# A change to a kernel

A Trainium2 kernel in Tile for eight cores. Each change is traced through the code before it is run; then its result is given, and at the end why.

## The inputs

From the reference program:

~~~python
D_MODEL = 2048
BATCH = 1
SEQ = 256
DEPTH = 1
CHUNK = 64
Q_BLOCK = 128
ROPE_THETA = 10000.0
EPS = 1e-6
DA_HEADS = 8
DA_HEAD_DIM = 128
DA_V_DIM = 2 * DA_HEAD_DIM
DA_QK_WIDTH = DA_HEADS * 2 * DA_HEAD_DIM
DA_WIDTH = DA_HEADS * DA_V_DIM
RW_HEAD_DIM = 64
RW_HEADS = D_MODEL // RW_HEAD_DIM
RW_WIDTH = RW_HEADS * RW_HEAD_DIM
RW_DECAY_RANK = max(32, int(round(math.sqrt(D_MODEL) * 1.8 / 32)) * 32)
RW_AAA_RANK = max(32, int(round(math.sqrt(D_MODEL) * 1.8 / 32)) * 32)
RW_GATE_RANK = max(32, int(round(0.6 * D_MODEL ** 0.8 / 32)) * 32)
RW_GN_EPS = 1e-5 * RW_HEAD_DIM
RW_TOTAL = 3 * RW_WIDTH + RW_DECAY_RANK + RW_AAA_RANK + RW_GATE_RANK
D_FF = -(-8 * D_MODEL // (3 * 256)) * 256
OFF_DA_Q = 0
OFF_DA_K = OFF_DA_Q + DA_QK_WIDTH
OFF_DA_V = OFF_DA_K + DA_QK_WIDTH
OFF_RW = OFF_DA_V + DA_WIDTH
OFF_GATE = OFF_RW + RW_TOTAL
N_IN = OFF_GATE + 2 * D_MODEL
kernel_name = "hybrid_diffattn_rwkv7_gated_block"
~~~

The reference program's inputs, by name, type and shape, before any split over the cores:

~~~text
x: bfloat16 [1, 256, 2048]
w_in: bfloat16 [1, 2048, 16832]
b_gate: bfloat16 [1, 4096]
g_mix_pre: bfloat16 [1, 2048]
g_mix_post: bfloat16 [1, 2048]
g_ffn_pre: bfloat16 [1, 2048]
g_ffn_post: bfloat16 [1, 2048]
da_lambda_q: bfloat16 [1, 2, 128]
da_lambda_k: bfloat16 [1, 2, 128]
da_subln_g: bfloat16 [1, 256]
rw_mu: bfloat16 [1, 6592]
rw_w0: bfloat16 [1, 2048]
rw_w_up: bfloat16 [1, 96, 2048]
rw_a0: bfloat16 [1, 2048]
rw_a_up: bfloat16 [1, 96, 2048]
rw_g_up: bfloat16 [1, 256, 2048]
rw_k_k: bfloat16 [1, 2048]
rw_k_a: bfloat16 [1, 2048]
rw_r_k: bfloat16 [1, 32, 64]
rw_ln_w: bfloat16 [1, 2048]
rw_ln_b: bfloat16 [1, 2048]
w_branch_a: bfloat16 [1, 2048, 2048]
w_branch_b: bfloat16 [1, 2048, 2048]
w_out: bfloat16 [1, 2048, 2048]
w_ffn_in: bfloat16 [1, 2048, 11264]
w_ffn_out: bfloat16 [1, 5632, 2048]
~~~

## The kernel

This version passes the check below. Parts that the changes do not touch are left out, as marked.

~~~python
import math
import numpy as np
import ml_dtypes
import concourse.bass as bass
from concourse import mybir
from contextlib import ExitStack
ACT = mybir.ActivationFunctionType
ALU = mybir.AluOpType
AX = mybir.AxisListType
BF = mybir.dt.bfloat16
F32 = mybir.dt.float32
ALL8 = ("core_a", "core_b", "hbm")
def input_shard_spec():
    c3 = (None, None, ALL8)
    c2 = (None, ALL8)
    return {
        "w_branch_a": c3, "w_branch_b": c3, "w_out": (None, ALL8, None), "w_ffn_out": c3,
        "rw_w_up": c3, "rw_a_up": c3, "rw_g_up": c3,
        "rw_w0": c2, "rw_a0": c2, "rw_k_k": c2, "rw_k_a": c2,
        "rw_r_k": (None, ALL8, None), "rw_ln_w": c2, "rw_ln_b": c2,
        "g_ffn_post": c2,
    }
# ... lines 23 to 49 left out
def kernel(tc, ins, outs):
    nc = tc.nc
    V, S, G, PE, SY = nc.vector, nc.scalar, nc.gpsimd, nc.tensor, nc.sync
    out = outs[0]
    mm = PE.matmul
    P = 128
    with tc.sbuf_pool(name="cst", bufs=1) as cp, \
# ... lines 57 to 61 left out
        def acc_tile(name):
            return pacc.tile([P, 2, 256], F32, name=name, tag="acc")
        def rw_tile(name, shape=(P, 512), dt=F32):
            return prw.tile(list(shape), dt, name=name, tag="rw")
        def at_tile(name, shape=(P, 512), dt=F32):
            return pat.tile(list(shape), dt, name=name, tag="at")
# ... lines 68 to 72 left out
        xt = p1.tile([P, 2, 2048], BF, name="xt", tag="big")
        LOW = ap.tile([P, 8, 256], BF, name="LOW", tag="LOW")
        cont = ap.tile([P, 4096], BF, name="cont", tag="cont")
# ... lines 76 to 79 left out
        OA = ap.tile([P, 2, 8, 256], BF, name="OA", tag="OA")
        NW = 8
        def wtile(name):
            return wp.tile([P, 16, 256], BF, name=name, tag="w", bufs=NW)
        data, offs = _consts()
        cst_d = nc.inline_tensor(data, name="cst_tab")
        cst = cp.tile([P, data.shape[1]], BF, name="cst")
        def C(n):
            o, w = offs[n]
            return cst[:, o:o + w]
        pra = p1.tile([16, 128], BF, name="pra")
        prm = p1.tile([P, 128], BF, name="prm")
        prm2 = p1.tile([36, 128], BF, name="prm2")
        pT2 = cp.tile([P, 36], F32, name="pT2")
        onesb = cp.tile([P, 128], BF, name="onesb")
# ... lines 95 to 100 left out
        S.dma_start(out=cst[:, 0:128], in_=cst_d[:, 0:128])
# ... lines 102 to 105 left out
        W = ins["w_in"][0].rearrange("(k p) c -> p k c", p=P)
        wlow = ap.tile([P, 16, 128], BF, name="wlow", tag="wl")
        for i in range(2):
            SY.dma_start(out=wlow[:, i * 8:i * 8 + 8, :], in_=W[:, i * 8:i * 8 + 8, bass.ds(pid * 56 + 12288, 128)])
        def load_w_dyn(name, off, pieces=2):
            t = wtile(name)
            n = 16 // pieces
            for i in range(pieces):
                SY.dma_start(out=t[:, i * n:(i + 1) * n, :],
                             in_=W[:, i * n:(i + 1) * n, bass.ds(pid * 256 + off, 256)])
            return t
        def vrow(r, apv, n):
            G.dma_start(out=prm[r:r + n, :], in_=apv.rearrange("(r c) -> r c", c=128))
        for j, o in ((48, 0), (50, 2048), (52, 4096)):
            SY.dma_start(out=prm[j:j + 2, :], in_=ins["rw_mu"][0, bass.ds(pid * 256 + o, 256)].rearrange("(r c) -> r c", c=128))
        SY.dma_start(out=prm[72:73, 0:56], in_=ins["rw_mu"][0, bass.ds(pid * 56 + 6144, 56)].rearrange("(r c) -> r c", r=1))
# ... lines 122 to 135 left out
        SY.dma_start(out=wup[0:56, 0, :], in_=wu[0:56, :])
        SY.dma_start(out=wup[0:40, 1, :], in_=wu[56:96, :])
        SY.dma_start(out=aup[40:56, 0, :], in_=au[0:16, :])
        SY.dma_start(out=aup[0:56, 1, :], in_=au[16:72, :])
        SY.dma_start(out=aup[0:24, 2, :], in_=au[72:96, :])
        SY.dma_start(out=cst[:, 128:768], in_=cst_d[:, 128:768])
        eye = C("eye")
        onesf = cp.tile([P, 128], F32, name="onesf")
        V.memset(onesf[:], 1.0)
        kcon = cp.tile([P, 4], F32, name="kcon")
# ... lines 146 to 149 left out
        mhalf = cp.tile([P, 16], F32, name="mhalf")
# ... lines 151 to 153 left out
        if True:
            sem_i = [0]
            def bcast(dst, src, pattern, acquire):
                s = cc.sems[sem_i[0]]
                sem_i[0] += 1
                inc = cc.remote_dma_broadcast_einops(dst, src, remote_sem=s, repeat=pattern)
                cc.wait_inc(s, inc, acquire=[acquire])
            man = ExitStack()
            man.enter_context(tc.manual_schedule(engines={mybir.EngineType.PE, mybir.EngineType.Activation, mybir.EngineType.DVE}))
            xg = p1.tile([P, 16, 256], BF, name="xg", tag="xg")
            gmT = cp.tile([P, 16], F32, name="gmT")
            S.preload_act_table_set("natural_log_exp_and_others")
            warm = at_tile("warm")
            def spin(n):
                for _ in range(n):
                    mm(warm[:, 0:128], onesb[:], onesb[:], start=True, stop=True)
            spin(22)
            pT = cp.tile([P, 128], F32, name="pT")
            def pv(j):
                return pT[:, j:j + 1]
            ss = cp.tile([P, 2], F32, name="ss")
            ss4 = cp.tile([P, 2, 4], F32, name="ss4")
            rstd = cp.tile([P, 2], F32, name="rstd")
            tsrc = {}
            KB = (0, 1, 2, 3)
            KO = [kb * 4 + i for kb in KB for i in range(4)]
# ... lines 180 to 182 left out
            for i, kb in enumerate(KB):
# ... lines 184 to 189 left out
                for t in range(2):
                    junk = p1.tile([P, 1024], BF, name="junk", tag="junk")
# ... lines 192 to 202 left out
            dg = cp.tile([P, 2, 128], F32, name="dg", tag="dg")
            def proj(ps, w, c0, lo=0, hi=16):
                for i in range(lo, hi):
                    k = KO[i]
                    mm(ps, w[:, k, c0:c0 + 128], xg[:, k, :], start=i == 0, stop=i == 15)
# ... lines 208 to 216 left out
            dp = cp.tile([P, 32], F32, name="dp")
# ... lines 218 to 221 left out
            rbc = cp.tile([P, 256], F32, name="rbc")
            V.tensor_copy(rbc[:], rps[:])
            def dv(j):
                return dp[:, j:j + 1]
            def shift_mix(dst, ps, mu, om, n=P, pm=None):
                pb = tp.tile([P, 258], BF, name="pb", bufs=3)
                pm = pm or tp.tile([P, 256], BF, name="pm", bufs=3)
                G.memset(pb[:, 1:2], 0.0)
                V.tensor_tensor(pb[:, 2:258], ps, rbc[:], ALU.mult)
                V.tensor_scalar(pm[:], pb[:, 1:257], mu, None, ALU.mult)
                return V.scalar_tensor_tensor(dst, pb[0:n, 2:258], om[0:n], pm[0:n, :], ALU.mult, ALU.add)
            lowx = ap.tile([64, 256], BF, name="lowx")
            shift_mix(lowx[:], lps[:], pv(72), dv(6), 64, cp.tile([P, 256], BF, name="pml", tag="gpost"))
            bcast(LOW[0:64], lowx[:], "R p f -> S p R f", LOW[:])
            gpost = cp.tile([P, 256], BF, name="gpost", tag="gpost")
# ... lines 237 to 240 left out
            lam_t = p1a.tile([P, 4, 128], BF, name="lam_t")
# ... lines 242 to 247 left out
            xow = ap.tile([32, 2048], BF, name="xow", tag="wl")
# ... lines 249 to 253 left out
            def load_w_st(name, src):
                t = wtile(name)
                sv = src.rearrange("(k p) c -> p k c", p=P)
                for i in range(2):
                    SY.dma_start(out=t[:, i * 8:(i + 1) * 8, :], in_=sv[:, i * 8:(i + 1) * 8, :])
                return t
# ... lines 260 to 266 left out
            FI = ins["w_ffn_in"][0].rearrange("(k p) c -> p k c", p=P)
# ... lines 268 to 281 left out
            rx = p1.tile([P, 2, 256], BF, name="rx")
            kx = p1.tile([P, 2, 256], BF, name="kx")
            vx = p1.tile([P, 2, 256], BF, name="vx")
            thl = p1a.tile([P, 2, 256], BF, name="thl")
            kk = p1a.tile([P, 512], BF, name="kk", tag="kk")
            sq = p1.tile([P, 512], BF, name="sq", tag="sq")
# ... lines 288 to 296 left out
            thw = p1a.tile([P, 512], F32, name="thw", tag="thw")
            tha = p1a.tile([P, 512], BF, name="tha", tag="tha")
# ... lines 299 to 318 left out
            nn = p1.tile([P, 512], F32, name="nn", tag="nn")
# ... lines 320 to 323 left out
            L = p1a.tile([P, 512], F32, name="L", tag="L")
# ... lines 325 to 327 left out
            rn = p1a.tile([P, 512], BF, name="rn", tag="rn")
            Gp = p1.tile([P, 512], BF, name="Gp", tag="Gp")
            Gm = p1.tile([P, 512], BF, name="Gm")
            Gx = p1.tile([P, 512], BF, name="Gx", tag="Gx")
            GC = cp.tile([P, 8], F32, name="GC")
# ... lines 333 to 338 left out
            pr = p1.tile([P, 1024], BF, name="pr", tag="junk")[:, 0:516].rearrange("p (a b) -> p a b", a=2)
            def evac_r(f, a):
                G.memset(pr[:, f, 1:2], 0.0)
                V.tensor_tensor(pr[:, f, 2:258], a[:, 0, :], rbc[:], ALU.mult)
            Kz = p1.tile([P, 2, 512], BF, name="Kz")
            Bz = p1.tile([P, 2, 512], BF, name="Bz")
            G.memset(Bz[:], 0.0)
            G.memset(Kz[:], 0.0)
            an = p1a.tile([P, 512], BF, name="an")
            G.tensor_scalar(an[:], tha[:], -0.5, -0.5, ALU.mult, ALU.add)
            ak = p1a.tile([P, 512], BF, name="ak")
# ... lines 350 to 357 left out
            AR = p1.tile([P, 4, 2, 128], BF, name="AR")
            def v4(t):
                return t[:].rearrange("p (a b) -> p a b", b=128)
# ... lines 361 to 372 left out
            ABK = p1.tile([P, 8, 4, 128], BF, name="ABK", tag="big")
            ABs, AKs, ABr, AKr = ([ABK[:, 2 * j + T] for T in range(2)] for j in range(4))
            Wc = p1.tile([P, 2, 4, 64], BF, name="Wc", tag="Gp")
            Uu = p1.tile([P, 2, 4, 64], BF, name="Uu", tag="Gx")
            Vz = p1.tile([P, 2, 2, 2, 128], BF, name="Vz")
            G.memset(Vz[:], 0.0)
            Khz = p1.tile([P, 2, 2, 2, 128], BF, name="Khz")
            Bhz = p1.tile([P, 2, 2, 2, 128], BF, name="Bhz")
            G.memset(Khz[:], 0.0)
            G.memset(Bhz[:], 0.0)
            Vu = p1.tile([P, 2, 2, 128], BF, name="Vu")
            Z01 = [tp.tile([P, 4, 128], BF, name=f"Z{T}") for T in range(2)]
            scale = 128 ** -0.5
            cr = p1.tile([P, 256], BF, name="cr")
            sr = p1.tile([P, 256], BF, name="sr")
            vt = p1.tile([P, 2, 256], BF, name="vt")
            ros = [p1.tile([P, 2, 256], BF, name=f"ro{i}") for i in range(2)]
            qr, kr = ros
            gate = [ap.tile([P, 2, 256], BF, name=f"gate{i}") for i in range(2)]
            late = []
            def gate_act():
                while late:
                    dst, gp = late.pop(0)
                    S.activation(gp[:], gp[:], ACT.Exp, scale=-1.0)
                    S.activation(gp[:], gp[:], ACT.Ln, bias=onesf[:, 0:1])
                    S.activation(dst, gp[:], ACT.Exp, scale=-1.0)
            def fillgen():
                for i, w in enumerate((wq, wkk)):
# ... lines 401 to 411 left out
                    rb = tp.tile([P, 2, 256], BF, name="rb", bufs=1)
                    qb = tp.tile([P, 2, 256], BF, name="qb", bufs=1)
# ... lines 414 to 427 left out
                for T in range(2):
                    ts = slice(T * 128, T * 128 + 128)
                    for i, w in enumerate((wga, wgb)):
                        for f in range(2):
# ... lines 432 to 436 left out
                            gp = p1.tile([P, 128], F32, name=f"gp{T}{i}{f}", tag=f"gp{i}{f}")
# ... lines 438 to 442 left out
            done = [0]
            def fill(n):
                for _ in range(n):
                    if next(fg, 0) == 0:
                        break
                    done[0] += 1
            def fill_to(n):
                fill(n - done[0])
            def amat(dst, Xz, T, part, mask):
                ps = rw_tile("amps", (P, 4, 128))
                for f in range(2):
                    for p in range(2):
                        o = f * 256 + T * 128
                        mm(ps[:, f * 2 + p, :], Xz[:, p, o:o + 128], AR[:, f * 2 + T, part, :], start=True, stop=True)
                V.tensor_tensor(dst, ps[:], mask, ALU.mult)
            def chunk_solve(T):
# ... lines 459 to 464 left out
                XX = tp.tile([P, 4, 128], BF, name=f"XX{T}")
# ... lines 466 to 469 left out
                Z = Z01[T]
                yield
                XT = ABs[T]
                def av():
                    ps = rw_tile("avps", (P, 4, 64))
                    for f in range(2):
                        for p in range(2):
                            mm(ps[:, f * 2 + p, :], AKs[T][:, f * 2 + p, :], Vu[:, T, f, p * 64:p * 64 + 64], start=True, stop=True)
                    S.copy(Z[:, :, 64:128], ps[:])
# ... lines 479 to 481 left out
                def sqx(X, XT, lev):
                    nxt = nx = None
                    if lev < 5:
# ... lines 485 to 487 left out
                        nxt = tp.tile([P, 4, 128], BF, name=f"XT{T}")
                        S.copy(nxt[:], xtp[:])
                        if lev < 4:
# ... lines 491 to 493 left out
                            nx = tp.tile([P, 4, 128], BF, name=f"XX{T}")
                            S.copy(nx[:], xp[:])
                    return nxt, nx
                def addz(XT, Z, lev):
                    zps = rw_tile("zps", (P, 4, 128))
                    for h in range(4):
                        mm(zps[:, h, :], XT[:, h, :], Z[:, h, :], start=True, stop=True)
                    if lev < 5:
                        zn = tp.tile([P, 4, 128], BF, name=f"Z{T}")
                        V.tensor_tensor(zn[:], zps[:], Z[:], ALU.add)
                        return zn
                    V.tensor_tensor(Wc[:, T], zps[:, :, 0:64], Z[:, :, 0:64], ALU.add)
                    V.tensor_tensor(Uu[:, T], zps[:, :, 64:128], Z[:, :, 64:128], ALU.add)
                lev0 = 0
                if T == 0:
# ... lines 509 to 516 left out
                    Z = addz(XT, Z, 0)
                    yield
                    Z = addz(XT1, Z, 1)
                    yield
                    XT, XX = XT2, XX2_
                    lev0 = 2
                for lev in range(lev0, 6):
                    nxt, nx = sqx(XX, XT, lev)
                    Z = addz(XT, Z, lev)
                    XT, XX = nxt, nx
                    yield
            def rparts(T):
                for dst, Xz in ((AKr[T], Kz), (ABr[T], Bz)):
                    amat(dst, Xz, T, 1, mask_ui)
            xoT = cp.tile([P, 2, 16, 16], BF, name="xoT")
            xog = cp.tile([P, 2, 16, 16], BF, name="xog", tag="rbx")
            gpp = cp.tile([P, 16], F32, name="gpp")
            ll = cp.tile([P, 2, 128], F32, name="ll", tag="dg")
            l2 = cp.tile([P, 2], F32, name="l2")
            lam = cp.tile([P, 1], F32, name="lam")
            oaT = ap.tile([P, 2, 2, 128], BF, name="oaT")
# ... lines 538 to 556 left out
            def softmax(t):
# ... lines 558 to 562 left out
                nb = tp.tile([P, 2], F32, name="nb")
                V.tensor_reduce(nb[:], sps[:, :, 0:nk], AX.X, ALU.max, negate=True)
                V.tensor_scalar(nb[:], nb[:], scale, None, ALU.mult)
                pe = tp.tile([P, 2, 256], F32, name="pe", bufs=1)
                sm = tp.tile([P, 2], F32, name="sm")
# ... lines 568 to 572 left out
                pd = tp.tile([P, 256], BF, name="pd")
# ... lines 574 to 577 left out
                pdT = tp.tile([P, 2, 128], BF, name="pdT")
# ... lines 579 to 585 left out
                so = tp.tile([P, 1], F32, name="so")
                rs = tp.tile([P, 1], F32, name="rs")
                oj = tp.tile([P, 256], BF, name="oj", bufs=1)
# ... lines 589 to 591 left out
                on = tp.tile([P, 256], BF, name="on", bufs=1)
# ... lines 593 to 601 left out
            Gh = p1.tile([P, 512], BF, name="Gh")
            Kh = p1.tile([P, 512], BF, name="Kh", tag="Kh")
            Bh = p1.tile([P, 512], BF, name="Bh", tag="Bh")
            gT = p1.tile([P, 512], BF, name="gT")
            rkr = p1.tile([P, 512], BF, name="rkr")
            DG = p1.tile([P, 3, 2, 128], BF, name="DG")
            Gmm = p1.tile([P, 3, 2, 128], BF, name="Gmm")
            M1 = p1.tile([P, 3, 2, 128], BF, name="M1")
            def hats():
                V.tensor_tensor(Gh[:].rearrange("p (c t) -> p c t", t=64), Gm[:].rearrange("p (c t) -> p c t", t=64),
                                GC[:].unsqueeze(2).broadcast_to([P, 8, 64]), ALU.mult)
                V.tensor_tensor(Bh[:], kb_[:], Gh[:], ALU.mult)
                V.tensor_tensor(Kh[:], kp[:], Gh[:], ALU.mult)
            def hatz(src, dst):
                tps = rw_tile("tps", (P, 4, 128), BF)
                for T in range(2):
                    for f in range(2):
                        o = f * 256 + T * 128
                        PE.transpose(tps[:, T * 2 + f, :], src[:, o:o + 128], eye)
                for q in range(2):
                    sl = slice(64 * q, 64 * q + 64)
                    S.copy(dst[sl, q].rearrange("p a b c -> p (a b) c"), tps[sl])
            def lowgate():
                zg = at_tile("zg", (P, 2, 256))
                for f in range(2):
                    for s in range(5):
                        mm(zg[:, f, :], gup[:, s, f * 128:(f + 1) * 128], sgl[:, s, :], start=s == 0, stop=s == 4)
                S.copy(gT[:], zg[:].rearrange("p a b -> p (a b)"))
            def bonus():
                bv = p1a.tile([P, 512], BF, name="bv", tag="kk")
                bps = at_tile("bps")
                mm(bps[:], C("bd"), rkr[:], start=True, stop=True)
                V.tensor_tensor(bv[:], bps[:], vx[:].rearrange("p a b -> p (a b)"), ALU.mult)
                for f in range(2):
                    sl = slice(f * 256, f * 256 + 256)
                    V.scalar_tensor_tensor(bv[:, sl], bv[:, sl], pv(66 + f), gT[:, sl], ALU.add, ALU.mult)
                for f in range(2):
                    sl = slice(f * 256, f * 256 + 256)
                    V.tensor_scalar(gT[:, sl], gT[:, sl], pv(64 + f), None, ALU.mult)
                return bv
            ARv = AR[:].rearrange("p (f t) a b -> p t f a b", f=2)
            ST = [None, Gmm[:, 0]]
            def chunk_state(c):
                T, q = c // 2, c % 2
                ps = rw_tile("gps", (P, 2, 128))
                for f in range(2):
                    mm(ps[:, f, :], Khz[:, q, T, f, :], Vu[:, T, f, :], start=True, stop=False)
                    mm(ps[:, f, :], Bhz[:, q, T, f, :], Uu[:, T, 2 * f:2 * f + 2, :].rearrange("p a b -> p (a b)"), start=False, stop=True)
                V.tensor_tensor(Gmm[:, c], ps[:], mask_bd, ALU.mult)
                if c:
                    ps = rw_tile("mps", (P, 2, 128))
                    for f in range(2):
                        mm(ps[:, f, :], Wc[:, T, 2 * f:2 * f + 2, :].rearrange("p a b -> p (a b)"), Bhz[:, q, T, f, :], start=True, stop=False)
                        mm(ps[:, f, :], eye, DG[:, c, f, :], start=False, stop=True)
                    V.tensor_tensor(M1[:, c], ps[:], mask_bd, ALU.mult)
            def chain(c):
                ps = rw_tile("sps", (P, 2, 128))
                for f in range(2):
                    mm(ps[:, f, :], eye, Gmm[:, c, f, :], start=True, stop=False)
                    mm(ps[:, f, :], M1[:, c, f, :], ST[c][:, f, :], start=False, stop=True)
                sn = p1.tile([P, 2, 128], BF, name=f"S{c + 1}")
                V.tensor_copy(sn[:], ps[:])
                ST.append(sn[:])
            def pad(T):
                for dz, du in ((Wz2, Wc), (Uz2, Uu)):
                    dzf = dz[:, T].rearrange("p (f c) i -> p f (c i)", f=2)
                    duf = du[:, T].rearrange("p (f c) i -> p f c i", f=2)
                    S.copy(dzf[:, :, 0:64], duf[:, :, 0, :])
                    S.copy(dzf[:, :, 192:256], duf[:, :, 1, :])
            def rhat(T):
                ps = rw_tile("rhps", (P, 2, 128))
                for f in range(2):
                    for p in range(2):
                        mm(ps[:, f, :], Wz2[:, T, 2 * f + p, :], ABr[T][:, 2 * f + p, :], start=p == 0, stop=p == 1)
                V.tensor_tensor(Rh[:, T], ps[:], ARv[:, T, :, 1, :], ALU.add)
            vlt = p1.tile([P, 2, 2, 128], F32, name="vlt", tag="nn")
            ysqt = p1.tile([P, 2, 2, 128], BF, name="ysqt", tag="sq")
            def y_out(T):
# ... lines 680 to 699 left out
                rg = p1.tile([P, 2, 128], BF, name=f"rg{T}")
                S.activation(rg[:], vl, ACT.Exp, scale=-0.5)
                V.tensor_tensor(rg[:], rg[:], glv[:, T], ALU.mult)
                ob = ap.tile([P, 2, 128], BF, name=f"ob{T}")
# ... lines 704 to 707 left out
            mA = ap.tile([P, 2, 2, 128], BF, name="mA")
            m2 = ap.tile([P, 2, 2, 128], BF, name="m2")
            def branch_a(T, f):
                ts = slice(T * 128, T * 128 + 128)
                a = rw_tile(f"bra{T}{f}", (P, 2, 256))
                for k in range(16):
                    mm(a[:, 0, 0:128], wba[:, k, f * 128:f * 128 + 128], OA[:, T, k // 2, (k % 2) * 128:(k % 2) * 128 + 128], start=k == 0, stop=k == 15)
                V.tensor_tensor(mA[:, T, f, :], gate[0][:, f, ts], a[:, 0, 0:128], ALU.mult)
            def branch_b(T, only=None):
                ts = slice(T * 128, T * 128 + 128)
                for f in (range(2) if only is None else (only,)):
                    a = rw_tile(f"brb{T}{f}", (P, 2, 256))
                    for k in range(16):
                        mm(a[:, 0, 0:128], wbb[:, k, f * 128:f * 128 + 128], OB[:, T, k // 2, (k % 2) * 128:(k % 2) * 128 + 128], start=k == 0, stop=k == 15)
                    mB = tp.tile([P, 128], F32, name="mB", bufs=1)
                    V.tensor_tensor(mB[:], gate[1][:, f, ts], a[:, 0, 0:128], ALU.mult)
                    V.tensor_tensor(m2[:, T, f, :], mA[:, T, f, :], mB[:], ALU.add)
            def mix(T, SRC):
                for j in range(4):
                    a = acc_tile(f"mix{T}{j}") if j % 2 == 1 else rw_tile(f"mix{T}{j}", (P, 2, 256))
                    av = a[:].rearrange("p a b -> p (a b)").rearrange("p (f t) -> p f t", t=128)
                    for f in range(4):
                        ft = j * 4 + f
                        for k in range(2):
                            mm(av[:, f, :], wo[:, k, ft * 128:(ft + 1) * 128], m2[:, T, k, :], start=k == 0, stop=k == 1)
                    dst = SRC[:, :, 4 * j:4 * j + 4, :].rearrange("p s f t -> p f s t")
                    src = av.rearrange("p f (s t) -> p f s t", t=16)
                    if j % 2 == 1:
                        V.tensor_copy(dst, src)
                    else:
                        S.copy(dst, src)
                sm_ = cc.sems[sem_i[0]]
                sem_i[0] += 1
                inc = cc.remote_dma_broadcast_einops(RX[T][:], SRC.rearrange("p s f t -> p s (f t)"),
                                                     remote_sem=sm_, rearrange="R p S f -> S p R f")
                cc.wait_inc(sm_, inc, acquire=[RX[T][:]])
            def rs16(st, name, T):
                ln = cp.tile([P, 16], F32, name=name + "l", tag="rsl")
                r_ = cp.tile([P, 16], F32, name=name)
                S.activation(ln[:], st[:], ACT.Ln, scale=1.0 / 2048, bias=kcon[:, 1:2])
                S.activation(r_[:], ln[:], ACT.Exp, scale=-0.5)
                return r_
            x1s = [None, None]
            def norm(T):
                mg, sq1, hg, sq2 = nbuf(T)
                ms = rw_tile(f"ms{T}", (P, 16, 16))
                for r in range(8):
                    mm(ms[:].rearrange("p a b -> p (a b)"), eye, RX[T][:, r, :], start=r == 0, stop=r == 7)
                S.activation(sq1, ms[:], ACT.Square)
                V.tensor_tensor(sq2, ms[:], gpp[:].unsqueeze(2).broadcast_to([P, 16, 16]), ALU.mult)
                V.tensor_tensor(mg, ms[:], pT2[:, 0:16].unsqueeze(2).broadcast_to([P, 16, 16]), ALU.mult)
                yield
                st1 = at_tile(f"st1{T}", (P, 16))
                for f in range(16):
                    mm(st1[:], onesb[:], sq1[:, f, :], start=f == 0, stop=f == 15)
                r1 = rs16(st1, f"r1{T}", T)
                x1 = ap.tile([P, 16, 16], BF, name=f"x1{T}")
                r1x = r1[:].unsqueeze(1).broadcast_to([P, 16, 16])
                V.tensor_tensor(hg, sq2, r1x, ALU.mult)
                V.tensor_tensor(hg, hg, xog[:, T], ALU.add)
                bcast(H2[:, T], hg.rearrange("p a b -> p (a b)"), "R p f -> S p R f", H2[:, T])
                V.tensor_tensor(mg, mg, r1x, ALU.mult)
                V.tensor_tensor(x1[:], mg, xoT[:, T], ALU.add)
                S.activation(sq2, x1[:], ACT.Square)
                x1s[T] = x1
                yield
                st2 = at_tile(f"st2{T}", (P, 16))
                for f in range(16):
                    mm(st2[:], onesb[:], sq2[:, f, :], start=f == 0, stop=f == 15)
                r2o = rs16(st2, f"r2o{T}", T)
                bcast(R2[:, T], r2o[:], "R p f -> S p R f", R2[:, T])
                yield
            def vmix():
                for T in range(2):
                    S.copy(Z01[T][:, :, 0:64], tps[:, 2 * T:2 * T + 2, :].rearrange("p a (b c) -> p (a b) c", b=2))
                vps = at_tile("vps", (P, 4, 128))
                for T in range(2):
                    for f in range(2):
                        mm(vps[:, T * 2 + f, :], vx[:, f, T * 128:(T + 1) * 128], C("cen"), start=True, stop=True)
                S.copy(Vu[:].rearrange("p a b c -> p (a b) c"), vps[:])
# ... lines 788 to 790 left out
            for T in range(2):
                for f in range(2):
                    PE.transpose(tps[:, T * 2 + f, :], AR[:, f * 2 + T, 0, :], eye)
            g0, g1 = chunk_solve(0), chunk_solve(1)
            next(g0)
            next(g0)
# ... lines 797 to 806 left out
            vx_ = shift_mix(vx[:, 1, :], a21[:, 0, :], pv(53), dv(5))
            man.close()
            man.enter_context(tc.manual_schedule(engines={mybir.EngineType.PE, mybir.EngineType.Activation}))
            Vzf = Vz[:].rearrange("p a b c d -> p (a b) (c d)")
            Vuf = Vu[:].rearrange("p a b c -> p (a b) c")
            fill(12)
            next(g0)
            G.tensor_copy(Vzf[:, :, 0:64], Vuf[:, :, 0:64])
            G.tensor_copy(Vzf[:, :, 192:256], Vuf[:, :, 64:128])
            Uz2 = p1a.tile([P, 2, 4, 128], BF, name="Uz2", tag="L")
            Wz2 = p1a.tile([P, 2, 4, 128], BF, name="Wz2", tag="thw")
            G.memset(Uz2[:], 0.0)
            G.memset(Wz2[:], 0.0)
            for c in (1, 2):
                for f in range(2):
                    G.tensor_scalar(DG[:, c, f, :], eye, GC[:, f * 4 + c:f * 4 + c + 1], None, ALU.mult)
            fill(6)
            next(g0)
            with tc.issue_after((vx_).ins):
                for f in range(2):
                    pm = tp.tile([P, 256], BF, name="pm", bufs=3)
                    V.tensor_scalar(pm[:], pr[:, f, 1:257], pv(48 + f), None, ALU.mult)
                    V.scalar_tensor_tensor(rx[:, f, :], pr[:, f, 2:258], dv(f), pm[:], ALU.mult, ALU.add)
                V.tensor_scalar(sgl[:], sgl[:], 0.5, 0.5, ALU.mult, ALU.add)
                hats()
                V.tensor_tensor(AR[:, :, 1, :], rx[:].rearrange("p f (t b) -> p (f t) b", b=128), v4(Gp), ALU.mult)
            next(g1)
            next(g0)
            fill(6)
            next(g0)
            next(g1)
            lowgate()
            next(g0)
            rparts(0)
            next(g1)
            fill(6)
            next(g0)
            hatz(Kh, Khz)
            hatz(Bh, Bhz)
            lam_own()
            Rh = p1.tile([P, 2, 2, 128], BF, name="Rh", tag="Kh")
            colA.close()
            OB = ap.tile([P, 2, 8, 256], BF, name="OB", tag="cont")
            H2 = ap.tile([P, 2, 8, 256], BF, name="H2")
            R2 = ap.tile([P, 2, 8, 16], F32, name="R2")
            RX = [ap.tile([P, 8, 256], BF, name="RX0", tag="LOW"), ap.tile([P, 8, 256], BF, name="RX1", tag="wl")]
            x1d = [nc.dram_tensor(f"x1_all{T}", [128, 2048], BF) for T in range(2)]
            colO = ExitStack()
            cc = colO.enter_context(tc.collective(replica_groups=[list(range(8))], shared_outs=[
                OA[:], OB[:], RX[0][:], RX[1][:], H2[:], R2[:]], sems=10))
            sem_i[0] = 0
            pad(0)
            s0, s1 = softmax(0), softmax(1)
            fill(8)
            next(g1)
            rhat(0)
            chunk_state(0)
# ... lines 864 to 867 left out
            prv = bv[:].rearrange("p (f t b) -> p t f b", f=2, b=128)
            y0, y1 = y_out(0), y_out(1)
            fill(8)
            next(y0)
            next(g1)
            fill(8)
            next(y0)
            fill(6)
            next(g1)
            next(s0)
            fill(8)
            chunk_state(1)
            next(s0)
            next(g1)
            fill(8)
            next(s0)
            next(s1)
            fill(10)
            chain(1)
            next(s1)
            next(s0)
            next(g1)
            fill(16)
            rparts(1)
            next(s1)
            next(s0)
            fill(16)
            next(s1)
            pad(1)
            fill(16)
            next(s1)
            gate_act()
            fill_to(160)
            rhat(1)
            chunk_state(2)
            gate_act()
            chain(2)
            branch_a(0, 0)
            next(y1)
            branch_a(0, 1)
            next(y1)
            branch_b(0)
            SRC0 = p1.tile([P, 16, 256], BF, name="SRC0", tag="big")
            def nbuf(T):
                if T == 0:
                    return [SRC0[:, 8 + i, :].rearrange("p (a b) -> p a b", a=16) for i in range(4)]
                return [p2.tile([P, 16, 16], BF, name=f"nb{i}")[:] for i in range(4)]
            fill(10)
            mix(0, SRC0[:, 0:8, :].rearrange("p s (f t) -> p s f t", t=16))
            n0, n1 = norm(0), norm(1)
            fill_to(192)
            gate_act()
            fill_to(212)
            gate_act()
            next(n0)
            fill(100)
            next(n0)
            gate_act()
            branch_a(1, 0)
            branch_a(1, 1)
            ph1.close()
            p2 = ph2.enter_context(tc.sbuf_pool(name="ph2", bufs=1, reuse_waits="tile"))
            tp = ph2.enter_context(tc.sbuf_pool(name="tp2", bufs=2, reuse_waits="tile"))
            SRC1 = p2.tile([P, 8, 16, 16], BF, name="SRC1")
            F1 = [p2.tile([P, 8, 4, 128], BF, name=f"F1{T}") for T in range(2)]
            F2 = [p2.tile([P, 8, 128], BF, name=f"F2{T}") for T in range(2)]
            F3 = [p2.tile([P, 9, 128], BF, name=f"F3{T}") for T in range(2)]
            Y = [p2.tile([P, 8, 258], BF, name=f"Y{t}") for t in range(2)]
            shared = [F1[0][:], F1[1][:], F2[0][:], F2[1][:], F3[0][:], F3[1][:], Y[0][:], Y[1][:], x1d[0][:, :], x1d[1][:, :]]
            w45 = []
            for gu_ in range(2):
                t = wtile(f"w45{gu_}")
                for h in range(2):
                    SY.dma_start(out=t[:, h * 8:h * 8 + 8, :],
                                 in_=FI[:, h * 8:h * 8 + 8, bass.ds(pid * 704 + 5632 * gu_ + 448, 256)])
                w45.append(t)
            w5 = p2.tile([P, 16, 2, 64], BF, name="w5")
            FO = ins["w_ffn_out"][0].rearrange("(r c) n -> r c n", c=704)
            wfo = []
            for i, t0 in enumerate((0, 2)):
                t = wtile(f"wfo{i}")
                for r in range(8):
                    SY.dma_start(out=t[:, 2 * r:2 * r + 2, :],
                                 in_=FO[r, t0 * 128:(t0 + 2) * 128, :].rearrange("(t p) n -> p t n", p=P))
                wfo.append(t)
            t = wtile("wfo2")
            SY.dma_start(out=t[:, 0:8, :], in_=FO[:, 512:640, :].rearrange("r p n -> p r n"))
            FOh = FO[:, 640:704, :].rearrange("(i two) p n -> two p i n", two=2)
            for two in range(2):
                SY.dma_start(out=t[two * 64:two * 64 + 64, 8:12, :], in_=FOh[two])
            wfo.append(t)
            X1 = p2.tile([P, 2, 2048], BF, name="X1")
            def x1_out(T):
                x1t = p2.tile([16, 2048], BF, name=f"x1t{T}")
                for h in range(2):
                    xps = at_tile(f"x1ps{T}{h}", (16, 8, 128), BF)
                    for f in range(8):
                        PE.transpose(xps[:, f, :], x1s[T][:, h * 8 + f, :], eye)
                    V.tensor_copy(x1t[:, h * 1024:(h + 1) * 1024], xps[:].rearrange("p a b -> p (a b)"))
                bcast(x1d[T][:, :], x1t[:], "R p f -> S (R p) f", x1d[T][:, :])
                SY.dma_start(out=X1[:, T, :], in_=x1d[T][:, :])
            def dstage():
                colO.close()
                c_ = ph2.enter_context(tc.collective(replica_groups=[list(range(8))], shared_outs=shared, sems=10))
                sem_i[0] = 0
                return c_
            def glu(dst, gps, ups, r2g, r2u, n, shape):
                g = tp.tile([P, 256], F32, name="gg")
                sg = tp.tile([P, 256], BF, name="gs")
                u = tp.tile([P, 256], BF, name="uu")
                def v(t):
                    w = t[0:n, 0:shape * 128]
                    return w if shape == 1 else w.rearrange("p (a b) -> p a b", b=128)
                V.tensor_tensor(v(g), gps, r2g, ALU.mult)
                ls = S.activation(v(sg), v(g), ACT.Silu)
                V.tensor_tensor(v(u), ups, r2u, ALU.mult)
                V.tensor_tensor(dst, v(sg), v(u), ALU.mult)
                return ls
            def lg(i, gu_, k):
                if i < 4:
                    return wfi[i // 2][gu_][:, k, (i % 2) * 128:(i % 2) * 128 + 128]
                return w45[gu_][:, k, 64:192]
            def v16(ps):
                return ps.rearrange("p (a b) -> p a b", b=16)
            fo = [[p2.tile([P, 4, 128], BF, name=f"fo0{T}"), p2.tile([P, 128], BF, name=f"fo1{T}"), p2.tile([64, 128], BF, name=f"fo2{T}")] for T in range(2)]
            h2s = [H2[:, T].rearrange("p r (f t) -> p r f t", t=16) for T in range(2)]
            r2s = [R2[:, T].rearrange("p a b -> p (a b)") for T in range(2)]
            def ff_in(T, b):
                h2 = h2s[T]
                r2x = r2s[T].unsqueeze(1).broadcast_to([P, 2, 128])
                a = rw_tile(f"ff{T}{b}", (P, 2, 256))
                av = a[:].rearrange("p j (i t) -> p j i t", t=128)
                for i in range(2):
                    for j in range(2):
                        for k in range(16):
                            mm(v16(av[:, j, i, :]), lg(2 * b + i, j, k), h2[:, :, k, :], start=k == 0, stop=k == 15)
                    yield
                glu(fo[T][0][:, 2 * b:2 * b + 2, :], av[:, 0], av[:, 1], r2x, r2x, P, 2)
                yield
            def ff_z(T):
                h2, r2 = h2s[T], r2s[T]
                a = rw_tile(f"ffz{T}", (P, 2, 256))
                for j in range(2):
                    for k in range(16):
                        mm(v16(a[:, j, 0:128]), lg(4, j, k), h2[:, :, k, :], start=k == 0, stop=k == 15)
                for k in range(16):
                    mm(v16(a[:, 0, 128:256]), w5[:, k].rearrange("p a b -> p (a b)"), h2[:, :, k, :], start=k == 0, stop=k == 15)
                glu(fo[T][1][:], a[:, 0, 0:128], a[:, 1, 0:128], r2, r2, P, 1)
                return glu(fo[T][2][:], a[0:64, 0, 128:256], a[64:128, 0, 128:256], r2[0:64], r2[64:128], 64, 1)
            def f_ag1(T):
                bcast(F1[T][:].rearrange("p r t f -> p r (t f)"), fo[T][0][:].rearrange("p t f -> p (t f)"), "R p f -> S p R f", F1[T][:])
            def f_ag2(T):
                bcast(F2[T][:], fo[T][1][:], "R p f -> S p R f", F2[T][:])
                sm_ = cc.sems[sem_i[0]]
                sem_i[0] += 1
                inc = cc.remote_dma_broadcast_einops(F3[T][0:64, 1:9, :], fo[T][2][:], remote_sem=sm_, repeat="R p f -> S p R f")
                inc += cc.remote_dma_broadcast_einops(F3[T][64:128, 0:8, :], fo[T][2][:], remote_sem=sm_, repeat="R p f -> S p R f")
                cc.wait_inc(sm_, inc, acquire=[F3[T][:]])
            branch_b(1, 0)
            branch_b(1, 1)
            mix(1, SRC1[:])
            next(n0)
            def run(T, b, mid=None, late=None):
                g = ff_in(T, b)
                next(g)
                if mid:
                    next(mid)
                next(g)
                if late:
                    next(late)
                next(g)
            man.close()
            man.enter_context(tc.manual_schedule(engines={mybir.EngineType.PE, mybir.EngineType.Activation, mybir.EngineType.DVE}))
            ga, gb = ff_in(0, 0), ff_in(0, 1)
            next(ga)
            next(ga)
            next(n1)
            next(gb)
            next(n1)
            next(gb)
            next(n1)
            pre18 = S.preload_act_table_set("silu_and_others")
            for gu_ in range(2):
                S.copy(w5[:, :, gu_, :], w45[gu_][:, :, 192:256])
            next(ga)
            next(gb)
            cc = dstage()
            f_ag1(0)
# ... lines 1056 to 1063 left out
            f_ag2(1)
            man.close()
            man.enter_context(tc.manual_schedule(engines={mybir.EngineType.PE, mybir.EngineType.Activation,
                                                          mybir.EngineType.DVE, mybir.EngineType.Pool}))
            def ffn_out(t):
                steps = []
                for r in range(8):
                    for i in range(4):
                        steps.append((F1[t][:, r, i, :], wfo[i // 2][:, 2 * r + i % 2, :]))
                for r in range(8):
                    steps.append((F2[t][:, r, :], wfo[2][:, r, :]))
                for i in range(4):
                    steps.append((F3[t][:, 2 * i + 1, :], wfo[2][:, 8 + i, :]))
                n = len(steps)
                yg = p2.tile([P, 258], BF, name=f"yg{t}")
                yj = tp.tile([P, 256], BF, name="yj")
                ysum = tp.tile([P, 2], F32, name="ysum")
                nh = 1 + t
                w = 256 // nh
                for h in range(nh):
                    cs = slice(h * w, h * w + w)
                    yp = (acc_tile(f"yo{t}")[:, 0, 0:w] if h == 0 else rw_tile(f"yo{t}{h}")[:, 0:w])
                    for i, (f_, w_) in enumerate(steps):
                        mm(yp, f_, w_[:, cs], start=i == 0, stop=i == n - 1)
                    S.activation(yj[:, cs], yp, ACT.Square, accum_out=ysum[:, h:h + 1])
                    V.tensor_tensor(yg[:, cs], yp, gpost[:, cs], ALU.mult)
                if nh == 2:
                    V.tensor_tensor(ysum[:, 0:1], ysum[:, 0:1], ysum[:, 1:2], ALU.add)
                V.tensor_copy(yg[:, 256:257], ysum[:, 0:1])
                V.tensor_tensor(yg[:, 257:258], ysum[:, 0:1], yg[:, 256:257], ALU.subtract)
                sm_ = cc.sems[sem_i[0]]
                sem_i[0] += 1
                inc = cc.remote_dma_broadcast_einops(Y[t][:], yg[:], remote_sem=sm_, repeat="R p f -> S p R f")
                if t == 1:
                    G.dma_start(out=out[0, 0:128, :], in_=ot0[0][:].rearrange("p a b -> p (a b)"))
                cc.wait_inc(sm_, inc, acquire=[Y[t][:]])
            ot0 = []
            def final(t):
                sst = tp.tile([P, 1], F32, name="sst")
                V.tensor_reduce(sst[:], Y[t][:, :, 256:258], AX.XY, ALU.add)
                rr_ = tp.tile([P, 1], F32, name="rr_")
                S.activation(rr_[:], sst[:], ACT.Ln, scale=1.0 / 2048, bias=kcon[:, 1:2])
                S.activation(rr_[:], rr_[:], ACT.Exp, scale=-0.5)
                ot = p2.tile([P, 8, 256], BF, name=f"ot{t}")
                X1v = X1[:, t].rearrange("p (r c) -> p r c", r=8)
                for q in range(2, 4):
                    qs = slice(q * 2, q * 2 + 2)
                    S.activation(ot[:, qs], Y[t][:, qs, 0:256], ACT.Copy, scale=rr_[:])
                for q in range(4):
                    qs = slice(q * 2, q * 2 + 2)
                    if q < 2:
                        V.tensor_scalar(ot[:, qs], Y[t][:, qs, 0:256], rr_[:], None, ALU.mult)
                    V.tensor_tensor(ot[:, qs], ot[:, qs], X1v[:, qs], ALU.add)
                    if t:
                        (S if q == 1 else SY).dma_start(out=out[0, 128:256, q * 512:(q + 1) * 512], in_=ot[:, qs].rearrange("p a b -> p (a b)"))
                ot0.append(ot)
            with tc.issue_after((ls).ins):
# ... lines 1121 to 1124 left out
            final(1)
            man.close()
            ph2.close()
~~~

## The check

Each version is built for the chip and then run in the instruction-level simulator with its race detector on. The run must end, and the outputs must be finite and agree with the reference within bounds. A version can fail by a data race, a semaphore race, a deadlock, NaN or inf, wrong values, a read of memory that it has not written, or a refusal by the build. The simulator fills memory that was never written with NaN and refuses most reads of bytes that still belong to an earlier tile. Tile gives a tile its slot at its first write; tiles of one tag take their slots in the order in which the code first writes them, while other ready work may be reordered; a deadlock over slots is found when the kernel is built.

## Change 1, to the kernel above

~~~diff
--- before.py
+++ after.py
@@ -881,32 +881,35 @@
             next(g1)
             fill(8)
             next(s0)
+            fill(8)
+            next(s0)
             next(s1)
-            fill(10)
+            fill(6)
             chain(1)
             next(s1)
+            next(g1)
+            fill(12)
             next(s0)
-            next(g1)
-            fill(16)
             rparts(1)
+            fill(8)
             next(s1)
-            next(s0)
-            fill(16)
+            fill(14)
             next(s1)
             pad(1)
-            fill(16)
-            next(s1)
-            gate_act()
-            fill_to(160)
+            fill(10)
             rhat(1)
             chunk_state(2)
+            fill(8)
+            next(s1)
+            fill_to(160)
             gate_act()
+            branch_a(0, 0)
             chain(2)
-            branch_a(0, 0)
-            next(y1)
             branch_a(0, 1)
             next(y1)
-            branch_b(0)
+            branch_b(0, 0)
+            next(y1)
+            branch_b(0, 1)
             SRC0 = p1.tile([P, 16, 256], BF, name="SRC0", tag="big")
             def nbuf(T):
                 if T == 0:
@@ -917,13 +920,13 @@
             n0, n1 = norm(0), norm(1)
             fill_to(192)
             gate_act()
-            fill_to(212)
+            fill_to(208)
             gate_act()
+            fill_to(224)
             next(n0)
-            fill(100)
+            branch_a(1, 0)
             next(n0)
             gate_act()
-            branch_a(1, 0)
             branch_a(1, 1)
             ph1.close()
             p2 = ph2.enter_context(tc.sbuf_pool(name="ph2", bufs=1, reuse_waits="tile"))
@@ -932,24 +935,24 @@
             F1 = [p2.tile([P, 8, 4, 128], BF, name=f"F1{T}") for T in range(2)]
             F2 = [p2.tile([P, 8, 128], BF, name=f"F2{T}") for T in range(2)]
             F3 = [p2.tile([P, 9, 128], BF, name=f"F3{T}") for T in range(2)]
-            Y = [p2.tile([P, 8, 258], BF, name=f"Y{t}") for t in range(2)]
+            Y = [p2.tile([P, 8, 129], F32, name=f"Y{t}") for t in range(2)]
             shared = [F1[0][:], F1[1][:], F2[0][:], F2[1][:], F3[0][:], F3[1][:], Y[0][:], Y[1][:], x1d[0][:, :], x1d[1][:, :]]
             w45 = []
             for gu_ in range(2):
-                t = wtile(f"w45{gu_}")
+                w45.append(wtile(f"w45{gu_}"))
+            for gu_ in (1, 0):
                 for h in range(2):
-                    SY.dma_start(out=t[:, h * 8:h * 8 + 8, :],
+                    SY.dma_start(out=w45[gu_][:, h * 8:h * 8 + 8, :],
                                  in_=FI[:, h * 8:h * 8 + 8, bass.ds(pid * 704 + 5632 * gu_ + 448, 256)])
-                w45.append(t)
             w5 = p2.tile([P, 16, 2, 64], BF, name="w5")
             FO = ins["w_ffn_out"][0].rearrange("(r c) n -> r c n", c=704)
             wfo = []
-            for i, t0 in enumerate((0, 2)):
-                t = wtile(f"wfo{i}")
+            for i in range(2):
+                wfo.append(wtile(f"wfo{i}"))
+            for i in (1, 0):
                 for r in range(8):
-                    SY.dma_start(out=t[:, 2 * r:2 * r + 2, :],
-                                 in_=FO[r, t0 * 128:(t0 + 2) * 128, :].rearrange("(t p) n -> p t n", p=P))
-                wfo.append(t)
+                    SY.dma_start(out=wfo[i][:, 2 * r:2 * r + 2, :],
+                                 in_=FO[r, 2 * i * 128:(2 * i + 2) * 128, :].rearrange("(t p) n -> p t n", p=P))
             t = wtile("wfo2")
             SY.dma_start(out=t[:, 0:8, :], in_=FO[:, 512:640, :].rearrange("r p n -> p r n"))
             FOh = FO[:, 640:704, :].rearrange("(i two) p n -> two p i n", two=2)
@@ -1023,8 +1026,12 @@
                 inc = cc.remote_dma_broadcast_einops(F3[T][0:64, 1:9, :], fo[T][2][:], remote_sem=sm_, repeat="R p f -> S p R f")
                 inc += cc.remote_dma_broadcast_einops(F3[T][64:128, 0:8, :], fo[T][2][:], remote_sem=sm_, repeat="R p f -> S p R f")
                 cc.wait_inc(sm_, inc, acquire=[F3[T][:]])
+            man.close()
+            man.enter_context(tc.manual_schedule(engines={mybir.EngineType.PE, mybir.EngineType.Activation, mybir.EngineType.DVE}))
+            ga, gb = ff_in(0, 0), ff_in(0, 1)
             branch_b(1, 0)
             branch_b(1, 1)
+            next(ga)
             mix(1, SRC1[:])
             next(n0)
             def run(T, b, mid=None, late=None):
@@ -1036,10 +1043,6 @@
                 if late:
                     next(late)
                 next(g)
-            man.close()
-            man.enter_context(tc.manual_schedule(engines={mybir.EngineType.PE, mybir.EngineType.Activation, mybir.EngineType.DVE}))
-            ga, gb = ff_in(0, 0), ff_in(0, 1)
-            next(ga)
             next(ga)
             next(n1)
             next(gb)
@@ -1075,7 +1078,9 @@
                 for i in range(4):
                     steps.append((F3[t][:, 2 * i + 1, :], wfo[2][:, 8 + i, :]))
                 n = len(steps)
-                yg = p2.tile([P, 258], BF, name=f"yg{t}")
+                yg = p2.tile([P, 129], F32, name=f"yg{t}")
+                ysf = yg[:, 128:129]
+                ygb = yg[:, 0:128].bitcast(BF)
                 yj = tp.tile([P, 256], BF, name="yj")
                 ysum = tp.tile([P, 2], F32, name="ysum")
                 nh = 1 + t
@@ -1085,12 +1090,11 @@
                     yp = (acc_tile(f"yo{t}")[:, 0, 0:w] if h == 0 else rw_tile(f"yo{t}{h}")[:, 0:w])
                     for i, (f_, w_) in enumerate(steps):
                         mm(yp, f_, w_[:, cs], start=i == 0, stop=i == n - 1)
-                    S.activation(yj[:, cs], yp, ACT.Square, accum_out=ysum[:, h:h + 1])
-                    V.tensor_tensor(yg[:, cs], yp, gpost[:, cs], ALU.mult)
+                    S.activation(yj[:, cs], yp, ACT.Square, accum_out=(ysum[:, h:h + 1] if nh == 2 else ysf))
+                    V.tensor_tensor(ygb[:, cs], yp, gpost[:, cs], ALU.mult)
                 if nh == 2:
-                    V.tensor_tensor(ysum[:, 0:1], ysum[:, 0:1], ysum[:, 1:2], ALU.add)
-                V.tensor_copy(yg[:, 256:257], ysum[:, 0:1])
-                V.tensor_tensor(yg[:, 257:258], ysum[:, 0:1], yg[:, 256:257], ALU.subtract)
+                    V.tensor_tensor(ysf, ysum[:, 0:1], ysum[:, 1:2], ALU.add)
+                    final_add(0)
                 sm_ = cc.sems[sem_i[0]]
                 sem_i[0] += 1
                 inc = cc.remote_dma_broadcast_einops(Y[t][:], yg[:], remote_sem=sm_, repeat="R p f -> S p R f")
@@ -1098,25 +1102,40 @@
                     G.dma_start(out=out[0, 0:128, :], in_=ot0[0][:].rearrange("p a b -> p (a b)"))
                 cc.wait_inc(sm_, inc, acquire=[Y[t][:]])
             ot0 = []
+            rr1 = [None]
             def final(t):
                 sst = tp.tile([P, 1], F32, name="sst")
-                V.tensor_reduce(sst[:], Y[t][:, :, 256:258], AX.XY, ALU.add)
+                V.tensor_reduce(sst[:], Y[t][:, :, 128:129], AX.XY, ALU.add)
                 rr_ = tp.tile([P, 1], F32, name="rr_")
+                rr1[0] = rr_
                 S.activation(rr_[:], sst[:], ACT.Ln, scale=1.0 / 2048, bias=kcon[:, 1:2])
                 S.activation(rr_[:], rr_[:], ACT.Exp, scale=-0.5)
                 ot = p2.tile([P, 8, 256], BF, name=f"ot{t}")
                 X1v = X1[:, t].rearrange("p (r c) -> p r c", r=8)
                 for q in range(2, 4):
                     qs = slice(q * 2, q * 2 + 2)
-                    S.activation(ot[:, qs], Y[t][:, qs, 0:256], ACT.Copy, scale=rr_[:])
-                for q in range(4):
-                    qs = slice(q * 2, q * 2 + 2)
-                    if q < 2:
-                        V.tensor_scalar(ot[:, qs], Y[t][:, qs, 0:256], rr_[:], None, ALU.mult)
-                    V.tensor_tensor(ot[:, qs], ot[:, qs], X1v[:, qs], ALU.add)
-                    if t:
-                        (S if q == 1 else SY).dma_start(out=out[0, 128:256, q * 512:(q + 1) * 512], in_=ot[:, qs].rearrange("p a b -> p (a b)"))
+                    S.activation(ot[:, qs], Y[t][:, qs, 0:128].bitcast(BF), ACT.Copy, scale=rr_[:])
                 ot0.append(ot)
+                if t:
+                    for q in range(4):
+                        final_add(1, q)
+                else:
+                    for q in range(2):
+                        qs = slice(q * 2, q * 2 + 2)
+                        V.tensor_scalar(ot[:, qs], Y[t][:, qs, 0:128].bitcast(BF), rr_[:], None, ALU.mult)
+            def final_add(t, q=None):
+                ot = ot0[t]
+                X1v = X1[:, t].rearrange("p (r c) -> p r c", r=8)
+                if t == 0:
+                    for q in range(2):
+                        qs = slice(q * 4, q * 4 + 4)
+                        V.tensor_tensor(ot[:, qs], ot[:, qs], X1v[:, qs], ALU.add)
+                    return
+                qs = slice(q * 2, q * 2 + 2)
+                if q < 2:
+                    V.tensor_scalar(ot[:, qs], Y[t][:, qs, 0:128].bitcast(BF), rr1[0][:], None, ALU.mult)
+                V.tensor_tensor(ot[:, qs], ot[:, qs], X1v[:, qs], ALU.add)
+                (S if q == 1 else SY).dma_start(out=out[0, 128:256, q * 512:(q + 1) * 512], in_=ot[:, qs].rearrange("p a b -> p (a b)"))
             with tc.issue_after((ls).ins):
                 S.preload_act_table_set("natural_log_exp_and_others")
             ffn_out(0)
~~~

### Trace

**1. The diff, hunk by hunk, without judgement.**
- Phase 1 order: the calls of `fill`, `s0`, `s1`, `g1`, `rhat(1)`, `chunk_state(2)`, `branch_a(0,0)`, `y1` move. `branch_b(0)` splits into two calls. One `gate_act()` goes. PSUM tags rw, at and acc, and the SBUF `gp` tags, are touched.
- `fill_to(212)` and `fill(100)` become `fill_to(208)` and `fill_to(224)`. `branch_a(1,0)` moves ahead of the second `next(n0)`.
- `Y` becomes `[P,8,129]` F32.
- `w45` and `wfo`: tiles are named first and loaded in the order 1, 0 (tag "w").
- Manual scheduling of DVE starts before `branch_b(1,*)`. The first `next(ga)` comes before `mix(1)`.
- `yg` becomes `[P,129]` F32 with `ygb` and `ysf` views. The sum is sent as one fp32.
- `final` is split. `final_add` is new, and `final_add(0)` runs inside `ffn_out(1)`.

**2. Do the generators still get the same number of steps?** From the first `next(s0)`, the old order gives `s0` five steps and `s1` five.
- New `s0`: the three context steps (one before and one after `chunk_state(1)`, one after `next(g1)`), the added one, and one after `fill(12)`: five.
- New `s1`: before `fill(6)`, after `chain(1)`, after `fill(8)`, after `fill(14)`, after the later `fill(8)`: five.
- `g1` after `chunk_state(1)`: one context step and one moved step, two as before. The moved one precedes `pad(1)`, which reads `Wc[:, 1]` and `Uu[:, 1]`.
- `y1`: two steps, both after `chain(2)`, which appends the state.

The bodies of softmax, y_out and the start of chunk_solve are left out. The counts close the question of lost steps.

**3. Is any phase 1 reader now ahead of its writer?** `branch_a(0,0)` reads `OA[:, 0]` after the fifth step of `s0` and `gate[0]` after `gate_act()`. `rhat(1)` reads `Wz2[:, 1]` after `pad(1)` and `ABr[1]` after `rparts(1)`. `chunk_state(2)` reads `Wc` and `Uu` for T=1 after the last `g1`, and `Vu`, `Khz`, `Bhz` from earlier. `branch_b(0,0)` reads `OB[:, 0]`, which `y0` sends, and `mA[:, 0, 0]`, written by `branch_a(0,0)`. `branch_b(0,1)` reads `mA[:, 0, 1]`, written by `branch_a(0,1)`. `mix(0)` follows both. `SRC0` (tag big) is first written in `mix(0)`, after the printed reads of `ABK`. No reader has overtaken its writer.

The single-buffer tiles `pe`, `oj`, `on` see less overlap, since `s0` step 4 now precedes `s1` step 1. That direction adds no cycle.

**4. Do the gates get finished?** Visible old fills before `fill_to(160)` are 12+6+6+6+8+8+8+6+8+8+10+16+16+16 = 134, plus any in left-out lines. The new ones are 76+8+6+12+8+14+10+8 = 142.

T=1 has four gate blocks of 16 contraction steps each, 64 in all. At one yield per matmul, 160+64 = 224, with block ends at 176, 192, 208, 224. The new targets 192, 208, 224 are these ends. The old 160 would likewise end T=0, and there `branch_b(0)` had to find `gate[1]` for T=0 complete.

Would the last block's evacuation come after the 224th yield? Then `late` would lack one entry and `branch_b(1,1)` would read an unwritten `gate[1][:, 1, 128:256]`. The yield lines belong to the left-out part of fillgen, so this cannot be settled. The match at 160 speaks for evacuation before the yield.

**5. Can the `gp` slots deadlock?** Tags are `gp{i}{f}`, so T=1 takes the T=0 slot after its activations. `gate_act()` follows `fill_to(160)`, and the first T=1 `gp` write comes near 176. The removed earlier `gate_act()` only emptied entries sooner. With 142 visible fills, the left-out ones would need more than 30 to reach that write. The later order 192, gate, 208, gate, 224, and the last gate before `ph1.close()`, empties the rest.

**6. Is `branch_a(1,0)` early?** It reads `gate[0][:, 0, 128:256]`, whose block ends at 176 and whose activations come at the 192 call. `OA[:, 1]` comes from the fifth step of `s1`. Beside its own PSUM tile it writes only `mA[:, 1, 0]`. The order is sound.

**7. Weight slots.** The first writes on tag "w" are now w451, w450, wfo1, wfo0, wfo2. A slot is taken at first write, so naming the tiles earlier holds nothing. Does a consumer use one of a pair while the other still waits? `ff_z` reads both `w45`, the `w5` copy reads both, and `ffn_out` reads both `wfo`. The number of slots needed at the end of each pair is unchanged. The addressing also holds: `wfo[i]` reads rows from `2*i*128`, that is 0 and 256, as `t0` of 0 and 2 did. Closed.

**8. The early `next(ga)`: a PSUM slot deadlock?** `ff00` takes an rw slot at its first matmul and keeps it until its `glu`. In between come `mix10`, `mix12`, `ms1`, `ff01`. Each mix tile is freed by an ACT copy that depends on its matmuls, and `ms1` by ACT and DVE operations of `norm(1)`. `ff00` and `ff01` already had to live together with `ms1` passing between. Slots come from a free pool, so the two mix tiles pass through the remaining slots one after another. No wait leads back to `ff00`.

Does PE wait in a circle across cores? `next(ga)` needs `H2[:, 0]`, sent in `norm(0)` step 2, earlier in every core's order. `mix(1)` is not needed for that. No cycle.

DVE manual order now covers `branch_b(1)` multiplies, `mix(1)` copies, then `n1`. That is the data order. `n0` step 3 has only PE, ACT and the broadcast.

**9. Collective semaphores.** `colO` hosts two sends each for OA, OB, mix, H2, R2: ten. The third group has F1, F2, F3, Y, x1, twice each: ten. Counts and the common order on all cores are unchanged.

**10. The packed `Y`.** 8×129×4 = 4128 bytes, equal to 8×258×2. `yg` is 516 bytes either way. `yg[:, 0:128].bitcast(BF)` is 256 bf16 in bytes 0 to 511, and `ysf` sits at byte 512, a multiple of 4 as the Trainium skill's SBUF page requires of an fp32 operand. `Y[t][:, qs, 0:128].bitcast(BF)` has unit inner step and row step 258 elements, giving `[P,2,256]`, the shape of `ot[:, qs]`.

Who writes every sent byte? For t=0, `accum_out=ysf` and one multiply over all 256 columns. For t=1, two halves of 128 columns and the add into `ysf`. All 516 bytes are written before the send. The reduce reads `128:129` of eight ranks as fp32, replacing the high and low bf16 pair with a more exact value.

**11. `final_add`.** It is defined before the first call of `ffn_out`. `ffn_out(1)` already read `ot0[0]`, so `final(0)` has to precede it. For t=0, ACT fills ranks 4 to 7 and DVE ranks 0 to 3. `final_add(0)` adds `X1` in halves 0 to 3 and 4 to 7, and the output DMA on G comes after it. For t=1, `rr1[0]` holds the t=1 scale and `ot0[1]` is appended before the loop. q of 0 and 1 scale on DVE, 2 and 3 were scaled on ACT. Each quarter is stored after its add.

**12. Weighing.** No certain fault follows from the printed lines. The riskiest access is the last gate block read by `branch_b(1,1)`, which `fill_to(224)` followed by `gate_act()` closes if evacuation precedes the yield, as the count at 160 suggests. Failing that, unwritten memory would be met first. The forecast is a pass.

Verdict before the run: it passes the check (chance of passing: 79 in 100).

### Result

The version passed the check.

## Why change 1 passed

A near version produced NaN or inf:

~~~text
concourse.bass_interp.WorkerFailure: Worker process crashed during simulation: 3 (exit code 1), 5 (exit code 1)
Worker 3 raised bass_rust.NonfiniteError: yg0_2435 has 1 nan elements, 0.0030281007751937986%
(The other workers' errors are in this exception's `raised`, and on stderr.)
~~~

From that version to this one (the hunks that bear on the fault; 3 others are left out):

~~~diff
--- before.py
+++ after.py
@@ -936,5 +936,5 @@
             F2 = [p2.tile([P, 8, 128], BF, name=f"F2{T}") for T in range(2)]
             F3 = [p2.tile([P, 9, 128], BF, name=f"F3{T}") for T in range(2)]
-            Y = [p2.tile([P, 8, 258], BF, name=f"Y{t}") for t in range(2)]
+            Y = [p2.tile([P, 8, 129], F32, name=f"Y{t}") for t in range(2)]
             shared = [F1[0][:], F1[1][:], F2[0][:], F2[1][:], F3[0][:], F3[1][:], Y[0][:], Y[1][:], x1d[0][:, :], x1d[1][:, :]]
             w45 = []
@@ -1079,6 +1079,7 @@
                     steps.append((F3[t][:, 2 * i + 1, :], wfo[2][:, 8 + i, :]))
                 n = len(steps)
-                yg = p2.tile([P, 258], BF, name=f"yg{t}")
-                ysf = yg[:, 256:258].bitcast(F32)
+                yg = p2.tile([P, 129], F32, name=f"yg{t}")
+                ysf = yg[:, 128:129]
+                ygb = yg[:, 0:128].bitcast(BF)
                 yj = tp.tile([P, 256], BF, name="yj")
                 ysum = tp.tile([P, 2], F32, name="ysum")
@@ -1091,5 +1092,5 @@
                         mm(yp, f_, w_[:, cs], start=i == 0, stop=i == n - 1)
                     S.activation(yj[:, cs], yp, ACT.Square, accum_out=(ysum[:, h:h + 1] if nh == 2 else ysf))
-                    V.tensor_tensor(yg[:, cs], yp, gpost[:, cs], ALU.mult)
+                    V.tensor_tensor(ygb[:, cs], yp, gpost[:, cs], ALU.mult)
                 if nh == 2:
                     V.tensor_tensor(ysf, ysum[:, 0:1], ysum[:, 1:2], ALU.add)
@@ -1105,5 +1106,5 @@
             def final(t):
                 sst = tp.tile([P, 1], F32, name="sst")
-                V.tensor_reduce(sst[:], Y[t][:, :, 256:258].bitcast(F32), AX.XY, ALU.add)
+                V.tensor_reduce(sst[:], Y[t][:, :, 128:129], AX.XY, ALU.add)
                 rr_ = tp.tile([P, 1], F32, name="rr_")
                 rr1[0] = rr_
~~~

The riskiest place is the fp32 sum sent beside bf16 data. The near version declared `yg` as `[P, 258]` BF and laid the sum over two bf16 columns: `ysf = yg[:, 256:258].bitcast(F32)`. Its message names `yg0` with one NaN element and 0.00303 %; 128 × 258 = 33024 elements, and one of them is that share. So the check counted in bf16, the dtype of the view `yg[:]` through which the send reads the tile. An fp32's low half is arbitrary mantissa bits; read as bf16, with bits 14 to 7 all ones and a nonzero rest, it is a NaN, though the sum is finite. The message does not name the column; the low half of one sum is the likely element, and its dependence on data fits an error in workers 3 and 5.

This version keeps it right with `yg = p2.tile([P, 129], F32, ...)` and `ysf = yg[:, 128:129]`: the sum is one whole element of its declared type. `ygb = yg[:, 0:128].bitcast(BF)` packs two bf16 per fp32 word. The upper one supplies the exponent, so a finite bf16 there gives a finite fp32. `Y` and its readers follow the same layout. The rule comes from the message, read against the code. The kernel before the change sent a bf16 value and a bf16 remainder, so each element was a genuine bf16.

On a chip. No chip run of this version is shown, and a pass in the simulator leaves that open.

The trace in hindsight. Step 10 decided the packed transfer: 516 bytes, byte 512 for the sum, every byte written before the send. It did not ask whether a tile filled through a view of one dtype is finite when the send reads it through a view of another, which is the risk the near run shows; its pass therefore rests on sound but incomplete reasons.

The recounts hold: 134 and 142 visible fills, five steps each for `s0` and `s1`, ten sends. Step 4's open doubt, whether the last gate evacuation precedes the 224th yield, rested on left-out fillgen lines; the pass settles that no unwritten gate was read. Step 8's "remaining slots" rested on an unprinted buffer count, and step 9 on unprinted OA and OB sends; the build and run settle both for the simulator.

To carry over. When a change packs two dtypes into one tile, check that each element is finite in the dtype of every view through which an instruction or a DMA reads it: an fp32 read through a bf16 view can show a NaN, while finite bf16 pairs read through an fp32 view stay finite.
